# A change to a kernel

A Trainium2 kernel in Tile. Each change is traced through the code before it is run; then its result is given, and at the end why.

## The inputs

From the reference program:

~~~python
D_MODEL = 1024
BATCH = 1
SEQ = 128
DEPTH = 2
DEC_BATCH = 1
DEC_SEQ = 512
PAST_LEN = 128
GRID_W = 64
CONV_W = 512
N_HEADS = 8
HEAD_DIM = 64
ATTN_W = N_HEADS * HEAD_DIM
POOL_W = 512
POOL_SIZES = (2, 4, 8, 16)
POOL_GROUP = POOL_W // len(POOL_SIZES)
N_BRANCH = 3
BRANCH_W = 512
WIN_H_MAX = 8
WIN_W = 16
Q_BLK_W = 16
K_BAND_W = Q_BLK_W + WIN_W
CTX_Q_BLOCK = 128
D_FF = 2816
CONV_K = 3
EPS = 1e-6
IN_W = 3 * CONV_W + 3 * ATTN_W + POOL_W + N_BRANCH * D_MODEL
kernel_name = "hybrid_diffusion_prefix_trunk_step"
F32 = jnp.float32
_drawn_inputs = setup_inputs
def setup_inputs(seed: int = 0) -> dict:
    key = jax.random.key(seed)
    ks = jax.random.split(key, 24)
    nrm = jax.random.normal
    D = D_MODEL
    return {
        "x_prompt": nrm(ks[0], (BATCH, SEQ, D), F32),
        "x_sample": nrm(ks[1], (DEC_BATCH, DEC_SEQ, D), F32),
        "cache_kv": nrm(ks[2], (DEC_BATCH, DEPTH, 2, N_HEADS, PAST_LEN, HEAD_DIM), F32),
        "c": nrm(ks[3], (DEC_BATCH, D), F32),
        "c_ctx": nrm(ks[4], (D,), F32),
        "w_mod": nrm(ks[5], (DEPTH, D, 6 * D), F32) * (0.5 * D ** -0.5),
        "b_mod": nrm(ks[6], (DEPTH, 6 * D), F32) * 0.02,
        "g_norm1": 1.0 + 0.02 * nrm(ks[7], (DEPTH, D), F32),
        "g_norm2": 1.0 + 0.02 * nrm(ks[8], (DEPTH, D), F32),
        "w_in": nrm(ks[9], (DEPTH, D, IN_W), F32) * D ** -0.5,
        "conv_w": nrm(ks[10], (DEPTH, CONV_K, CONV_W), F32) * CONV_K ** -0.5,
        "rpb": nrm(ks[11], (DEPTH, N_HEADS, 2 * WIN_H_MAX - 1, 2 * WIN_W - 1), F32) * 0.1,
        "pool_w": nrm(ks[12], (DEPTH, len(POOL_SIZES), POOL_GROUP, POOL_GROUP), F32) * POOL_GROUP ** -0.5,
        "pool_scale": 1.0 + 0.02 * nrm(ks[13], (DEPTH, POOL_W), F32),
        "w_branch": nrm(ks[14], (DEPTH, N_BRANCH, BRANCH_W, D), F32) * BRANCH_W ** -0.5,
        "w_out": nrm(ks[15], (DEPTH, D, D), F32) * D ** -0.5,
        "ffn_w_up": nrm(ks[16], (DEPTH, D, 2 * D_FF), F32) * D ** -0.5,
        "ffn_conv": nrm(ks[17], (DEPTH, CONV_K, D_FF), F32) * CONV_K ** -0.5,
        "ffn_w_down": nrm(ks[18], (DEPTH, D_FF, D), F32) * D_FF ** -0.5,
        "g_final": 1.0 + 0.02 * nrm(ks[19], (D,), F32),
    }
def setup_inputs(seed=0):
    import zlib
    import numpy as np
    out = dict(_drawn_inputs(seed))
    spreads = {}
    factors = {'cache_kv': 3.418,
     'g_norm1': 2.813,
     'g_norm2': 6.731,
     'rpb': 23.856,
     'pool_scale': 8.0,
     'g_final': 8.174}
    for name, (base, spread) in spreads.items():
        noise = np.random.default_rng([zlib.crc32(name.encode()), seed]).standard_normal(out[name].shape)
        drawn = base * np.exp(spread * noise) if base else spread * noise
        out[name] = __import__('jax').numpy.asarray(drawn.astype(out[name].dtype))
    for name, factor in factors.items():
        out[name] = (out[name] * factor).astype(out[name].dtype)
    return out
~~~

## The kernel

This version passes the check below.

~~~python
from contextlib import ExitStack
import numpy as np
import concourse.bacc as bacc
import concourse.bass as bass
import concourse.tile as tile
from concourse import mybir
from concourse._compat import with_exitstack
from concourse.bass_utils import run_bass_kernel_spmd
F32 = mybir.dt.float32
F32R = mybir.dt.float32r
AF = mybir.ActivationFunctionType
ALU = mybir.AluOpType
P = 128
D = 1024
KD = D // P
L = 2
NLAT = 512
NCTX = 128
N = NLAT + NCTX
HALF = 320
HL = 256
HC = 64
DFF = 2816
KF = DFF // P
EPS = 1e-6
BIG = 1e30
BAND = (0, 8, 24, 32)
VAR = (0, 1, 1, 2)
NTMP = 5
NRAW = 3
NW = 2
NLEAD = 3
SPARE = [(0, 512, ("qk", 10), ("qk", 10)), (512, 1024, ("qk", 10), ("qk", 10))]
KSPARE = (4, 4, 3)
FTAGS = [("yc", 8)] + [("g", 2)] * 2 + [("vm", 9)] * 9 + [("qk", 10)] * 10
VECN = {"b_mod": 48, "g1": 8, "g2": 8, "conv_w": 12, "ffn_conv": 66, "pool_scale": 4, "g_final": 8}
VEC = {}
NVEC = 0
for _name, _n in VECN.items():
    VEC[_name] = NVEC
    NVEC += _n * (1 if _name == "g_final" else 2)
PARTS = ((0, 11), (11, 22))
KSPLIT = (6, 5)
PADW = 644
LAT0, CTX0 = 1, 515
PPW = 672
PLAT0, PCTX0 = 8, 536
def halves(ap, n):
    return ap.rearrange("p (c n) -> p c n", c=2)
@with_exitstack
def hybrid_kernel(ctx: ExitStack, tc: tile.TileContext, a):
    nc = tc.nc
    const = ctx.enter_context(tc.tile_pool(name="const", bufs=1))
    wp = ctx.enter_context(tc.tile_pool(name="wp", bufs=1))
    act = ctx.enter_context(tc.tile_pool(name="act", bufs=1))
    sm = ctx.enter_context(tc.tile_pool(name="sm", bufs=3))
    psm = ctx.enter_context(tc.tile_pool(name="psm", bufs=2, space=bass.MemoryType.PSUM))
    pss = ctx.enter_context(tc.tile_pool(name="pss", bufs=2, space=bass.MemoryType.PSUM))
    dram = ctx.enter_context(tc.tile_pool(name="dram", bufs=1, space=bass.MemoryType.DRAM))
    vecs = const.tile([P, NVEC], F32, name="vecs")
    ident_four = const.tile([P, P + 2], F32, name="ident")
    ident, four = ident_four[:, :P], ident_four[:, P:]
    mask = const.tile([P, 3, 256], F32, name="mask")
    ones = const.tile([P, 1], F32, name="ones")
    nc.vector.memset(ones, 1.0)
    eps = const.tile([P, 1], F32, name="eps")
    nc.vector.memset(eps, EPS)
    def vec(name, l, i, n=1):
        o = VEC[name] + l * VECN[name] + i
        return vecs[:, o:o + n]
    mod = [const.tile([P, 48, 2], F32, name=f"mod{l}") for l in range(L)]
    scale1 = [const.tile([P, 2, 8, 2], F32, name=f"scale1_{l}") for l in range(L)]
    xs = dram.tile([P, KD, N], F32, name="xs")
    count = [0]
    turn = [0]
    mturn = [0]
    busy = [False]
    fturn = [0]
    lows = [None]
    def uid(s):
        count[0] += 1
        return f"{s}_{count[0]}"
    def big(tag, bufs, dt=F32):
        return act.tile([P, N], dt, tag=tag, bufs=bufs, name=uid(tag))
    def tmp(dt=F32, width=N):
        t = act.tile([P, PPW], dt, tag="tmp", bufs=NTMP, name=uid("tmp"))
        return t[:, :width]
    def mmps(own=None):
        mturn[0] += 1
        apart = mturn[0] % 3 == 0 and not busy[0] if own is None else own
        if apart:
            return psm.tile([P, 2, 512], F32, tag="m3", bufs=1, name=uid("m3"))
        return psm.tile([P, 2, 512], F32, tag="mm", name=uid("mm"))
    def smps():
        return pss.tile([P, 512], F32, tag="ps", name=uid("ps"))
    def block(src, n=1024, spare=None):
        raw = wp.tile([P, 1024], F32, tag="raw", bufs=NRAW, name=uid("raw"))
        nc.sync.dma_start(raw[:, :n], src)
        parts = []
        if spare is None:
            hi = wp.tile([P, 1024], F32R, tag="hi", bufs=NW, name=uid("hi"))
            lo = wp.tile([P, 1024], F32R, tag="lo", bufs=NW, name=uid("lo"))
            parts.append((0, n, hi, lo))
        else:
            for c0, c1, th, tl in spare:
                parts.append((c0, c1, big(*th, F32R), big(*tl, F32R)))
        for c0, c1, hi, lo in parts:
            nc.scalar.copy(hi[:, :c1 - c0], raw[:, c0:c1])
            lows[0] = nc.vector.tensor_tensor(lo[:, :c1 - c0], raw[:, c0:c1], hi[:, :c1 - c0].bitcast(F32), ALU.subtract)
        return parts
    def cols(blk, k, w=P):
        for c0, c1, hi, lo in blk:
            if c0 <= k * w < c1:
                return hi[:, k * w - c0:(k + 1) * w - c0], lo[:, k * w - c0:(k + 1) * w - c0]
    def gemm(ps, wts, xt, chunks=(0, 1)):
        n = len(wts)
        def go(k, w, v, first, last):
            for c in chunks:
                nc.tensor.matmul(ps[:, c, :HALF], lhsT=w, rhs=v[:, c * HALF:(c + 1) * HALF], start=first, stop=last)
        for k in range(n):
            go(k, wts[k][0], xt[k][0], k == 0, False)
            go(k, wts[k][0], xt[k][1], False, False)
        for k in range(n):
            go(k, wts[k][1], xt[k][0], False, k == n - 1)
    def split(src, hi, lo):
        nc.scalar.copy(hi, src)
        return nc.vector.tensor_tensor(lo, src, hi.bitcast(F32), ALU.subtract)
    def load_cond():
        out = []
        for name in ("c", "c_ctx"):
            t = act.tile([P, 1152], F32, tag="bm", bufs=2, name=uid("cond"))[:, :D]
            nc.sync.dma_start(t, a[name].to_broadcast([P, D]))
            nc.scalar.activation(t, t, AF.Silu)
            out.append(t)
        return out
    def mod_block(l, i, cond):
        acc = sm.tile([P, 2, 2], F32, tag="macc", name=uid("macc"))
        for hf in range(2):
            turn[0] += 1
            tag, w = (("pt", 768), ("kc", 512), ("pt", 768), ("vca", 512))[turn[0] % 4]
            raw = act.tile([P, w], F32, tag=tag, bufs=2 if tag == "pt" else 1, name=uid("mraw"))[:, :512]
            nc.sync.dma_start(raw, a["w_mod"][l, i, :, hf * 512:(hf + 1) * 512])
            for s in range(2):
                scr = big("yt", 1)
                nc.vector.scalar_tensor_tensor(scr[:, :512], raw, 1.0, cond[s][:, hf * 512:(hf + 1) * 512],
                                               ALU.mult, ALU.mult, accum_out=acc[:, s, hf:hf + 1])
        nc.vector.scalar_tensor_tensor(
            mod[l][:, i, :], acc[:, :, 0], vec("b_mod", l, i), acc[:, :, 1], ALU.add, ALU.add)
    def mod_scale(l, which, k):
        i = (1, 4)[which] * 8 + k
        nc.vector.tensor_scalar(scale1[l][:, which, k, :], mod[l][:, i, :], 1.0,
                                vec(("g1", "g2")[which], l, k), ALU.add, ALU.mult)
    def squares(x, c, n=1):
        acc = None
        for k in range(KD):
            sq = tmp() if n == 2 else act.tile([P, 384], F32, tag="s", bufs=4, name=uid("sq"))[:, :HALF]
            nc.scalar.activation(sq, x[k][:, c * HALF:(c + n) * HALF], AF.Square)
            if acc is None:
                acc = sq
                warm = sm.tile([P, 1], F32, tag="warm", bufs=1, name=uid("warm"))
                nc.scalar.activation(warm, sq[:, 0:1], AF.Sqrt)
            else:
                nc.vector.tensor_tensor(acc, acc, sq, ALU.add)
        return acc
    def rsqrt(st, v, r, t):
        nc.scalar.activation(t, st, AF.Sqrt, bias=eps, scale=1.0 / D)
        nc.vector.tensor_scalar(v, st, 1.0 / D, EPS, ALU.mult, ALU.add)
        nc.vector.reciprocal(r, t)
        nc.vector.scalar_tensor_tensor(t, v, -0.5, r, ALU.mult, ALU.mult)
        nc.vector.tensor_tensor(t, t, r, ALU.mult)
        nc.vector.scalar_tensor_tensor(r, t, 1.5, r, ALU.add, ALU.mult)
    def rstd(x, c, n=1):
        acc = squares(x, c, n)
        st = smps()
        for i in range(n):
            for b, o in enumerate((0, 128, 192)):
                nc.tensor.matmul(st[:, 3 * i + b:3 * i + b + 1], lhsT=acc[:, i * HALF + o:i * HALF + o + P], rhs=ones,
                                 start=True, stop=True)
        v, r, t = (sm.tile([P, 6], F32, tag=f"r{s}", name=uid(f"r{s}"))[:, :3 * n] for s in "vrt")
        rsqrt(st[:, :3 * n], v, r, t)
        out = []
        for i in range(n):
            rb = smps()
            for b, (o, w) in enumerate(((0, 128), (128, 128), (256, 64))):
                nc.tensor.matmul(rb[:, o:o + w], lhsT=r[:, 3 * i + b:3 * i + b + 1].to_broadcast([P, P]),
                                 rhs=ident[:, P - w:], start=True, stop=True)
            out.append(rb)
        return out
    def half_tiles(n=2):
        t = act.tile([P, 768], F32, tag="pt", bufs=2, name=uid("xr"))
        return [t[:, i * HALF:(i + 1) * HALF] for i in range(n)]
    def norm_tile(x, l, which, h, rb, k, c, t, on_pool):
        half = slice(c * HALF, (c + 1) * HALF)
        nc.vector.tensor_tensor(t, rb[:, :HALF], x[k][:, half], ALU.mult)
        sh = mod[l][:, (0, 3)[which] * 8 + k, :]
        sc = scale1[l][:, which, k, :]
        if on_pool:
            nc.gpsimd.tensor_scalar(t[:, :HL], t[:, :HL], sc[:, 0:1], sh[:, 0:1], ALU.mult, ALU.add)
        else:
            nc.scalar.activation(t[:, :HL], t[:, :HL], AF.Identity, bias=sh[:, 0:1], scale=sc[:, 0:1])
        nc.gpsimd.tensor_scalar(t[:, HL:], t[:, HL:], sc[:, 1:2], sh[:, 1:2], ALU.mult, ALU.add)
        split(t, h[k][0][:, half], h[k][1][:, half])
    def norm(x, l, which, h, rb):
        rbs = rb + rstd(x, 1)
        for c in range(2):
            for k in range(KD):
                if k % 2 == 0:
                    ts = half_tiles()
                norm_tile(x, l, which, h, rbs[c], k, c, ts[k % 2], k % 2)
    def pair_tiles(n, tag, bufs):
        return [(big(tag, bufs, F32R), big(tag, bufs, F32R)) for _ in range(n)]
    def lat(t):
        return t.rearrange("p (c n) -> p c n", c=2)[:, :, 0:HL]
    def ctxv(t):
        return t.rearrange("p (c n) -> p c n", c=2)[:, :, HL:HALF]
    def h2(t, w):
        return t.rearrange("p (c n) -> p c n", c=2)
    def proj_in(l, i, h):
        blk = block(a["w_in"][l, i])
        ps = mmps()
        gemm(ps, [cols(blk, k) for k in range(KD)], h)
        return ps
    def lead_block(src, i):
        return block(src(i), spare=SPARE if i >= NW else None)
    def leading(n, src, h):
        pss_ = [mmps() for _ in range(n)]
        blks = [lead_block(src, i) for i in range(n)]
        for c in range(2):
            for b, p in zip(blks, pss_):
                gemm(p, [cols(b, k) for k in range(KD)], h, chunks=(c,))
        return pss_
    def padded():
        t = tmp(width=PADW)
        nc.gpsimd.memset(t[:, 0:1], 0.0)
        nc.gpsimd.memset(t[:, 513:515], 0.0)
        nc.gpsimd.memset(t[:, 643:644], 0.0)
        return t
    def pad_views(t):
        return (h2(t[:, LAT0:LAT0 + NLAT], HL), h2(t[:, CTX0:CTX0 + NCTX], HC))
    def dwconv(t, name, l, i, n):
        acc = tmp(width=PADW)
        w = [vec(name, l, j * n + i) for j in range(3)]
        inner = slice(1, PADW - 1)
        nc.scalar.activation(acc[:, inner], t[:, inner], AF.Copy, scale=w[1])
        nc.vector.scalar_tensor_tensor(acc[:, inner], t[:, 0:PADW - 2], w[0], acc[:, inner], ALU.mult, ALU.add)
        nc.vector.scalar_tensor_tensor(acc[:, inner], t[:, 2:PADW], w[2], acc[:, inner], ALU.mult, ALU.add)
        return acc
    def load_x(src):
        out = []
        for k in range(KD):
            t = big("mx", 8)
            nc.sync.dma_start(t, src[:, k, :])
            out.append(t)
        return out
    def qkv(l, h, first):
        qs, ks = [], []
        def evac_q(ps):
            q = big("qk", 10)
            blocked = q[:, 0:NLAT].rearrange("p (j r i) -> p r j i", j=4, i=16)
            for c in range(2):
                nc.scalar.activation(blocked[:, 4 * c:4 * c + 4],
                                     ps[:, c, 0:HL].rearrange("p (r j i) -> p r j i", j=4, i=16), AF.Copy, scale=-0.125)
            nc.scalar.activation(h2(q[:, NLAT:], HC), ps[:, :, HL:HALF], AF.Copy, scale=-0.125)
            qs.append(q)
        def evac_k(ps):
            t = len(ks)
            kt = big("qk", 10)
            nc.scalar.copy(h2(kt[:, :NLAT], HL), ps[:, :, 0:HL])
            nc.scalar.copy(h2(kt[:, NLAT:], HC), ps[:, :, HL:HALF])
            nc.sync.dma_start(a["o_k"][l, t * P:(t + 1) * P, :], kt[:, NLAT:])
            ks.append(kt)
        for p in first or leading(NLEAD, lambda i: a["w_in"][l, 12 + i], h):
            evac_q(p)
        for t in range(NLEAD, 4):
            evac_q(proj_in(l, 12 + t, h))
        for t in range(4):
            evac_k(proj_in(l, 16 + t, h))
        vps = [mmps() for _ in range(3)]
        for b in range(4):
            blk = block(a["w_v"][l, b])
            for i in range(5):
                o = vps[i // 2][:, i % 2, :]
                tok = slice(i * P, (i + 1) * P)
                for kk in range(2):
                    k = 2 * b + kk
                    wh, wl = cols(blk, kk, 512)
                    xh, xl = h[k]
                    nc.tensor.matmul(o, lhsT=xh[:, tok], rhs=wh, start=(k == 0), stop=False)
                    nc.tensor.matmul(o, lhsT=xh[:, tok], rhs=wl, start=False, stop=False)
                    nc.tensor.matmul(o, lhsT=xl[:, tok], rhs=wh, start=False, stop=(k == KD - 1))
        vn = []
        for i in range(5):
            t = big("mx", 8)
            (nc.scalar.copy if i % 2 else nc.vector.tensor_copy)(t[:, :512], vps[i // 2][:, i % 2, :])
            vn.append(t)
        vb = [[big("vm", 9) for _ in range(2)] for _ in range(4)]
        vc = big("vm", 9)
        nc.sync.dma_start(vc[0:64, :512], vn[2][0:64, :512])
        nc.sync.dma_start(vc[64:128, :512], vn[4][64:128, :512])
        place = ((0, 0), (0, 64), (1, 0), (1, 64), (2, 64), (3, 0), (3, 64), (4, 0))
        for j in range(4):
            for r in range(8):
                ti, po = place[r]
                po += BAND[j]
                nc.sync.dma_start(vb[j][r // 4][(r % 4) * 32:(r % 4) * 32 + 32, :512], vn[ti][po:po + 32, :512])
        nc.sync.dma_start(a["o_v"][l], vc[:, :512])
        return qs, ks, vb, vc
    def softmax(s_ps, w, bias):
        s = act.tile([P, 384], F32, tag="s", bufs=4, name=uid("s"))
        m = sm.tile([P, 1], F32, tag="m", name=uid("m"))
        z = sm.tile([P, 1], F32, tag="z", name=uid("z"))
        if bias is not None:
            nc.vector.tensor_tensor_reduce(s[:, :w], s_ps[:, :w], bias, 1.0, 3e38, ALU.add, ALU.min, accum_out=m)
            src = s[:, :w]
        else:
            nc.vector.tensor_reduce(m, s_ps[:, :w], axis=mybir.AxisListType.X, op=ALU.min)
            src = s_ps[:, :w]
        nc.scalar.activation(s[:, :w], src, AF.Exp, bias=m, scale=-1.0, accum_out=z)
        nc.vector.reciprocal(z, z)
        nc.vector.tensor_scalar(s[:, :w], s[:, :w], z, None, ALU.mult)
        return s
    def attention(l, qs, ks, vb, vc):
        kc = act.tile([P, 512], F32, tag="kc", bufs=1, name=uid("kc"))
        nc.sync.dma_start(kc, a["kc"][l].rearrange("p t n -> p (t n)"))
        vca = act.tile([P, 512], F32, tag="vca", bufs=1, name=uid("vca"))
        nc.sync.dma_start(vca, a["vc"][l])
        ya = []
        todo = []
        def behind(ins):
            if todo:
                with tc.issue_after(ins.ins):
                    todo.pop()()
        def unit(t, j, bms):
            pt = act.tile([P, 768], F32, tag="pt", bufs=2, name=uid("pt")).rearrange("p (b e q) -> p b e q", b=3, e=2)
            sps = mmps(True)
            for e in range(2):
                hs = slice(e * 64, e * 64 + 64)
                kb = ks[t][hs, 0:NLAT].rearrange("p (r w) -> p r w", w=64)[:, :, BAND[j]:BAND[j] + 32]
                nc.tensor.matmul(sps[:, e, 0:256].rearrange("p (r c) -> p r c", c=32),
                                 lhsT=qs[t][hs, j * P:(j + 1) * P], rhs=kb, start=True, stop=True)
            for e in range(2):
                hs = slice(e * 64, e * 64 + 64)
                nc.tensor.matmul(sps[:, e, 256:384], lhsT=qs[t][hs, j * P:(j + 1) * P],
                                 rhs=kc[hs, t * P:(t + 1) * P], start=True, stop=True)
            for e in range(2):
                s = softmax(sps[:, e, :], 384, bms[e][:, VAR[j], :])
                tp = smps()
                for b in range(3):
                    ins = nc.tensor.transpose(tp[:, b * P:(b + 1) * P], s[:, b * P:(b + 1) * P], ident)
                nc.scalar.copy(pt[:, :, e, :], tp[:, :384].rearrange("p (b q) -> p b q", b=3))
                behind(ins)
            def values():
                if j == 0:
                    yts.append(big("yt", 1))
                y = smps()
                for b in range(3):
                    v = vb[j][b] if b < 2 else vca
                    for e in range(2):
                        nc.tensor.matmul(y[e * 64:e * 64 + 64, 0:P], lhsT=v[:, t * P + e * 64:t * P + e * 64 + 64],
                                         rhs=pt[:, b, e, :], start=(b == 0), stop=(b == 2))
                nc.vector.tensor_copy(
                    yts[t].rearrange("p (c n) -> p c n", c=2)[:, :, 0:HL]
                    .rearrange("p c (r w) -> p c r w", w=64)[:, :, :, 16 * j:16 * j + 16],
                    y[:, 0:P].rearrange("p (c r i) -> p c r i", c=2, i=16))
            todo.append(values)
        def context(t):
            pt = act.tile([P, 768], F32, tag="pt", bufs=2, name=uid("pt")).rearrange("p (b e q) -> p b e q", b=3, e=2)
            for e in range(2):
                hs = slice(e * 64, e * 64 + 64)
                sp = smps()
                nc.tensor.matmul(sp[:, 0:P], lhsT=qs[t][hs, NLAT:N], rhs=ks[t][hs, NLAT:N], start=True, stop=True)
                s = softmax(sp, P, None)
                tp = smps()
                ins = nc.tensor.transpose(tp[:, 0:P], s[:, 0:P], ident)
                nc.scalar.copy(pt[:, 0, e, :], tp[:, 0:P])
                behind(ins)
            def values():
                y = smps()
                for e in range(2):
                    nc.tensor.matmul(y[e * 64:e * 64 + 64, 0:P], lhsT=vc[:, t * P + e * 64:t * P + e * 64 + 64],
                                     rhs=pt[:, 0, e, :], start=True, stop=True)
                nc.vector.tensor_copy(ctxv(yts[t]), h2(y[:, 0:P], HC))
                yh, yl = big("qk", 10, F32R), big("qk", 10, F32R)
                split(yts[t], yh, yl)
                ya.append((yh, yl))
            todo.append(values)
        yts = []
        for t in range(4):
            bms = []
            for e in range(2):
                bm = act.tile([P, 1152], F32, tag="bm", bufs=2, name=uid("bm")).rearrange("p (v n) -> p v n", v=3)
                bms.append(bm)
                nc.gpsimd.memset(bm[:, :, 256:384], 0.0)
                nc.sync.dma_start(bm[:, :, 0:256], a["bias"][l, 2 * t + e])
                nc.gpsimd.tensor_tensor(bm[:, :, 0:256], mask, bm[:, :, 0:256], ALU.subtract)
            for j in range(4):
                unit(t, j, bms)
            context(t)
        todo.pop()()
        return ya
    def short_conv(l, t, h):
        if True:
            ps = proj_in(l, 4 + t, h)
            cg = tmp()
            nc.scalar.copy(h2(cg, HALF), ps[:, :, :HALF])
            ps = proj_in(l, 8 + t, h)
            pr = padded()
            for dst, src, g in zip(pad_views(pr), (ps[:, :, 0:HL], ps[:, :, HL:HALF]), (lat(cg), ctxv(cg))):
                nc.vector.tensor_tensor(dst, src, g, ALU.mult)
            cv = dwconv(pr, "conv_w", l, t, 4)
            ps = proj_in(l, t, h)
            y = tmp()
            for dst, src, g in zip((lat(y), ctxv(y)), (ps[:, :, 0:HL], ps[:, :, HL:HALF]), pad_views(cv)):
                nc.vector.tensor_tensor(dst, src, g, ALU.mult)
            yh, yl = big("yc", 8, F32R), big("yc", 8, F32R)
            split(y, yh, yl)
        return yh, yl
    def pool_sums(l, g, h):
        ps = proj_in(l, 24 + g, h)
        pz = tmp(width=PPW)
        nc.gpsimd.memset(pz[:, 0:PLAT0], 0.0)
        nc.gpsimd.memset(pz[:, PLAT0 + NLAT:PCTX0], 0.0)
        nc.gpsimd.memset(pz[:, PCTX0 + NCTX:PPW], 0.0)
        nc.scalar.copy(h2(pz[:, PLAT0:PLAT0 + NLAT], HL), ps[:, :, 0:HL])
        nc.scalar.copy(h2(pz[:, PCTX0:PCTX0 + NCTX], HC), ps[:, :, HL:HALF])
        s, y = tmp(width=PPW), tmp(width=PPW)
        src, step, width = pz, 1, PPW
        for _ in range(g + 1):
            width -= step
            nc.vector.tensor_tensor(s[:, :width], src[:, :width], src[:, step:step + width], ALU.add)
            src, step, s, y = s, step * 2, y, s
        s, y = y, s[:, :N]
        cn = tmp()
        nc.sync.dma_start(cn, a["inv_cnt"][g])
        half = step // 2
        for v, o, n in ((lat, PLAT0, NLAT), (ctxv, PCTX0, NCTX)):
            nc.vector.tensor_tensor(v(y), h2(s[:, o - half:o - half + n], n // 2), v(cn), ALU.mult)
            nc.vector.tensor_tensor(v(y), v(y), h2(pz[:, o:o + n], n // 2), ALU.subtract)
        dh, dl = big("mx", 8, F32R), big("mx", 8, F32R)
        split(y, dh, dl)
        return dh, dl
    def pool_project(l, g, d, pw):
        ps = mmps()
        gemm(ps, [cols(pw, g)], [d])
        y = tmp()
        nc.scalar.activation(h2(y, HALF), ps[:, :, :HALF], AF.Copy, scale=vec("pool_scale", l, g))
        yh, yl = big("vm", 9, F32R), big("vm", 9, F32R)
        split(y, yh, yl)
        return yh, yl
    def aside(ins, side, n):
        with tc.issue_after(ins.ins):
            for f in side[:n]:
                f()
        del side[:n]
    def branch(l, b, h, ys, merged, last=False, side=[]):
        parts = []
        for mp in range(4):
            for mi in range(2):
                m = 2 * mp + mi
                ps = proj_in(l, 28 + 8 * b + m, h)
                if mi == 0:
                    blk = block(a["w_branch"][l, b, mp])
                g = big("g", 2)
                nc.scalar.activation(h2(g, HALF), ps[:, :, :HALF], AF.Sigmoid)
                ps = mmps()
                gemm(ps, [cols(blk, mi * 4 + k) for k in range(4)], ys)
                if b == 0:
                    merged.append(big("mx", 8))
                    ins = nc.vector.tensor_tensor(h2(merged[m], HALF), ps[:, :, :HALF], h2(g, HALF), ALU.mult)
                else:
                    nc.vector.tensor_tensor(h2(g, HALF), ps[:, :, :HALF], h2(g, HALF), ALU.mult)
                    ins = nc.vector.tensor_tensor(merged[m], merged[m], g, ALU.add)
                if last:
                    hi, lo = big("yc", 8, F32R), big("vm", 9, F32R)
                    ins = split(merged[m], hi, lo)
                    parts.append((hi, lo))
                aside(ins, side, 1)
        return parts
    def residual(l, x, ps, m, part, chunks=(0, 1)):
        gt = mod[l][:, part * 8 + m, :]
        lo, hi = chunks[0], chunks[-1] + 1
        xv = h2(x[m], HALF)[:, lo:hi]
        for s, sl in enumerate((slice(0, HL), slice(HL, HALF))):
            ins = nc.vector.scalar_tensor_tensor(xv[:, :, sl], ps[:, lo:hi, sl], gt[:, s:s + 1], xv[:, :, sl],
                                                 ALU.mult, ALU.add)
        return ins
    def project(l, x, get, part, xt, n_last, side=[]):
        for m in range(KD - n_last):
            ps = mmps()
            gemm(ps, get(m), xt)
            aside(residual(l, x, ps, m, part), side, 2)
        if n_last:
            ms = range(KD - n_last, KD)
            blks = {m: get(m, i) for i, m in enumerate(ms)}
            pp = {m: mmps() for m in ms}
            for c in range(2):
                for m in ms:
                    gemm(pp[m], blks[m], xt, chunks=(c,))
                    residual(l, x, pp[m], m, part, chunks=(c,))
                if c == 0:
                    rb = rstd(x, 0)
            return rb
    def ffn_block(src, n=1024):
        fturn[0] += 1
        if fturn[0] % 3:
            return block(src, n)
        y = ("yc", 8)
        return block(src, n, [(0, 512, y, y), (512, n, y, y)])
    def feed_forward(l, x, h):
        lead = leading(NLEAD, lambda i: a["w_up"][l, i], h)
        side = []
        if l + 1 < L:
            cond = load_cond()
            side = mods(l, range(40, 48), cond) + mods(l + 1, range(48), cond)
        for f0, f1 in PARTS:
            gs = []
            for f in range(f0, f1):
                if f < NLEAD:
                    ps = lead[f]
                else:
                    blk = ffn_block(a["w_up"][l, f])
                    ps = mmps()
                    gemm(ps, [cols(blk, k) for k in range(KD)], h)
                u = padded()
                for dst, src in zip(pad_views(u), (ps[:, :, 0:HL], ps[:, :, HL:HALF])):
                    nc.scalar.copy(dst, src)
                cv = dwconv(u, "ffn_conv", l, f, KF)
                nc.scalar.activation(cv[:, 1:PADW - 1], cv[:, 1:PADW - 1], AF.Gelu_apprx_tanh)
                blk = ffn_block(a["w_up"][l, KF + f])
                ps = mmps()
                gemm(ps, [cols(blk, k) for k in range(KD)], h)
                y = tmp()
                for dst, src, g in zip((lat(y), ctxv(y)), (ps[:, :, 0:HL], ps[:, :, HL:HALF]), pad_views(cv)):
                    nc.vector.tensor_tensor(dst, src, g, ALU.mult)
                i = 2 * (f - f0)
                gh, gl = big(*FTAGS[i], F32R), big(*FTAGS[i + 1], F32R)
                ins = split(y, gh, gl)
                gs.append((gh, gl))
                aside(ins, side, 2 if f < f1 - 1 else 0)
            def wdown(m, i=0):
                out = []
                k0 = f0
                spare = iter([("yc", 8)] * 6)
                for n in KSPARE if i else KSPLIT:
                    places = [(0, n * P, next(spare), next(spare))] if i else None
                    src = a["w_down"][l, m, :, k0 * P:(k0 + n) * P]
                    blk = block(src, n * P, places) if f1 == KF and m >= KD - 2 else ffn_block(src, n * P)
                    out += [cols(blk, k) for k in range(n)]
                    k0 += n
                return out
            assert f1 < KF or not side
            rb = project(l, x, wdown, 5, gs, 2 if f1 == KF else 0, side)
        return rb
    def mods(l, idx, cond):
        def do(i):
            def go():
                mod_block(l, i, cond)
                if i // 8 in (1, 4):
                    mod_scale(l, i // 32, i % 8)
            return go
        return [do(i) for i in idx]
    def layer(l, x, rb):
        if l == 0:
            h, first = first_norm(x)
        else:
            first = None
            h = pair_tiles(KD, "h", 16)
            norm(x, l, 0, h, rb)
            for k in range(KD):
                nc.sync.dma_start(xs[:, k, :], x[k])
        qs, ks, vb, vc = qkv(l, h, first)
        ya = attention(l, qs, ks, vb, vc)
        merged = []
        yc, dp = [], []
        busy[0] = True
        for t in range(4):
            dp.append(pool_sums(l, t, h))
            yc.append(short_conv(l, t, h))
        pw = block(a["pool_w"][l], 512)
        yp = [pool_project(l, g, dp[g], pw) for g in range(4)]
        busy[0] = False
        side = []
        if l == 0:
            cond = load_cond()
            side = mods(0, range(16, 40), cond)
        branch(l, 0, h, yc, merged, side=side)
        branch(l, 2, h, yp, merged, side=side)
        mh = branch(l, 1, h, ya, merged, last=True, side=side)
        assert not side
        x = load_x(xs if l else a["x"])
        def wout(m, i=0):
            blk = block(a["w_out"][l, m], spare=SPARE if i >= NW else None)
            return [cols(blk, k) for k in range(KD)]
        rb = project(l, x, wout, 2, mh, NLEAD)
        h = pair_tiles(KD, "h", 16)
        norm(x, l, 1, h, rb)
        return x, feed_forward(l, x, h)
    def first_norm(x):
        rb = act.tile([P, 1152], F32, tag="bm", bufs=2, name=uid("rb"))[:, :N]
        for c, p in enumerate(rstd(x, 0, 2)):
            nc.scalar.copy(rb[:, c * HALF:(c + 1) * HALF], p[:, :HALF])
        h = pair_tiles(KD, "h", 16)
        blks, mm = [], None
        def shifts_scales(g, ps, tp):
            for k in range(KD):
                raw = big(*(("vm", 9) if k % 2 else ("yc", 8)))[:, :512]
                nc.sync.dma_start(raw, a["w_mod0"][g, k])
                j = k % 4 * 32
                mm = nc.tensor.matmul(ps[j:j + 32, :], lhsT=cc[:, k, :], rhs=raw, start=(k < 4), stop=(k >= 4))
            row = tmp(width=512)
            nc.scalar.copy(row, ps)
            for i in range(4):
                nc.tensor.matmul(tp[:, 2 * i:2 * i + 2], lhsT=row[:, i * P:(i + 1) * P], rhs=four, start=True, stop=True)
            for p in (1, 0):
                o = 8 * p + 2 * g
                nc.vector.tensor_tensor(mod[0][:, o:o + 2, :], tp[:, 4 * p:4 * p + 4].rearrange("p (k s) -> p k s", s=2),
                                        vec("b_mod", 0, o, 2).unsqueeze(2).to_broadcast([P, 2, 2]), ALU.add)
            for k in (2 * g, 2 * g + 1):
                mod_scale(0, 0, k)
            return mm
        def tiles(g):
            for k in (2 * g, 2 * g + 1):
                nc.vector.tensor_tensor(x[k], x[k], rb, ALU.mult)
                sh = mod[0][:, k, :]
                sc = scale1[0][:, 0, k, :]
                if k % 2:
                    nc.gpsimd.tensor_scalar(lat(x[k]), lat(x[k]), sc[:, 0:1], sh[:, 0:1], ALU.mult, ALU.add)
                else:
                    nc.scalar.activation(lat(x[k]), lat(x[k]), AF.Identity, bias=sh[:, 0:1], scale=sc[:, 0:1])
                nc.gpsimd.tensor_scalar(ctxv(x[k]), ctxv(x[k]), sc[:, 1:2], sh[:, 1:2], ALU.mult, ALU.add)
                lows[0] = split(x[k], *h[k])
        def lead(g):
            for k in (2 * g, 2 * g + 1):
                for b, p in zip(blks, pss_):
                    hi, lo = cols(b, k)
                    for i, (w, v) in enumerate(((hi, h[k][0]), (hi, h[k][1]), (lo, h[k][0]))):
                        for c in range(2):
                            mm = nc.tensor.matmul(p[:, c, :HALF], lhsT=w, rhs=v[:, c * HALF:(c + 1) * HALF],
                                                  start=k == 0 and i == 0, stop=k == KD - 1 and i == 2)
            return mm
        pair = mmps(True)
        shifts_scales(0, pair[:, 0, :], pair[:, 1, :])
        tiles(0)
        pss_ = [mmps() for _ in range(NLEAD)]
        banks = smps(), smps()
        with tc.issue_after(lows[0].ins):
            for i in range(NLEAD):
                blks.append(lead_block(lambda i: a["w_in"][0, 12 + i], i))
        mm = shifts_scales(1, *banks)
        for g in range(1, 4):
            with tc.issue_after(mm.ins):
                mm = lead(g - 1)
            with tc.issue_after(lows[0].ins):
                tiles(g)
            if g < 3:
                with tc.issue_after(mm.ins):
                    mm = shifts_scales(g + 1, *banks)
        lead(3)
        nc.sync.dma_start(mask, a["mask"])
        return h, pss_
    cc = tmp(width=512)
    nc.vector.memset(cc[:, :256], 0.0)
    cc, cin = cc[:, :256].rearrange("p (k n) -> p k n", n=32), cc[:, 256:272].rearrange("p (k s) -> p k s", s=2)
    nc.sync.dma_start(cin, a["c_cols"])
    nc.scalar.activation(cc[:, :, 0:2], cin, AF.Silu)
    x = load_x(a["x"])
    nc.sync.dma_start(ident_four, a["ident"])
    nc.sync.dma_start(vecs, a["vecs"])
    rb = None
    for l in range(L):
        x, rb = layer(l, x, rb)
    ys = [big("h", 16) for _ in range(KD)]
    rbs = rb + rstd(x, 1)
    for c in range(2):
        half = slice(c * HALF, (c + 1) * HALF)
        for k in range(KD):
            nc.vector.scalar_tensor_tensor(ys[k][:, half], x[k][:, half], vec("g_final", 0, k), rbs[c][:, :HALF],
                                           ALU.mult, ALU.mult)
            nc.sync.dma_start(a["o_y"][:, k, half], ys[k][:, half])
def _blocks(w, n):
    lead, (k, m) = w.shape[:-2], w.shape[-2:]
    w = w.reshape(lead + (k // P, P, m // n, n))
    i = len(lead)
    w = w.transpose(tuple(range(i)) + (i + 2, i + 1, i, i + 3))
    return w.reshape(lead + (m // n, P, k // P * n))
def _vector(v):
    return v.reshape(v.shape[0], -1, P).transpose(0, 2, 1)
def _taps(w):
    return w.reshape(L, 3, -1, P).transpose(0, 3, 1, 2).reshape(L, P, -1)
def _tokens(lat, ctx):
    both = np.concatenate([lat.reshape(2, HL, D), ctx.reshape(2, HC, D)], axis=1).reshape(N, D)
    return both.T.reshape(KD, P, N).transpose(1, 0, 2)
def _window_index():
    j = np.array([0, 1, 3])
    cs = np.clip(j * 16 - 8, 0, 32)
    qc = j[:, None] * 16 + np.arange(16)
    kc = cs[:, None] + np.arange(32)
    start = np.clip(qc - 8, 0, 48)
    valid = (kc[:, None, :] >= start[:, :, None]) & (kc[:, None, :] < start[:, :, None] + 16)
    dc = np.clip(kc[:, None, :] - qc[:, :, None] + 15, 0, 30)
    dr = np.arange(8)[None, :] - np.arange(8)[:, None] + 7
    shape = (8, 16, 3, 8, 32)
    dr = np.broadcast_to(dr[:, None, None, :, None], shape)
    dc = np.broadcast_to(dc.transpose(1, 0, 2)[None, :, :, None, :], shape)
    valid = np.broadcast_to(valid.transpose(1, 0, 2)[None, :, :, None, :], shape)
    return dr.reshape(P, 3, 256), dc.reshape(P, 3, 256), np.where(valid, 0.0, BIG).astype(np.float32).reshape(P, 3, 256)
def _inv_counts():
    out = np.zeros((4, N), np.float32)
    for g, w in enumerate((2, 4, 8, 16)):
        cnt = []
        for n in (NLAT, NCTX):
            t = np.arange(n)
            cnt.append(np.clip(t - w // 2 + w, 0, n) - np.clip(t - w // 2, 0, n))
        inv = [(np.float32(1) / c.astype(np.float32)).reshape(2, -1) for c in cnt]
        out[g] = np.concatenate(inv, axis=1).reshape(N)
    return np.broadcast_to(out[:, None, :], (4, P, N))
def kernel(x_prompt, x_sample, cache_kv, c, c_ctx, w_mod, b_mod, g_norm1, g_norm2, w_in, conv_w, rpb, pool_w,
           pool_scale, w_branch, w_out, ffn_w_up, ffn_conv, ffn_w_down, g_final):
    x_prompt, x_sample, cache_kv, rpb, w_branch = (np.asarray(t) for t in (x_prompt, x_sample, cache_kv, rpb, w_branch))
    w_in = np.asarray(w_in)
    dr, dc, mask = _window_index()
    v0 = 3 * 512 + 2 * 512
    ins = {
        "x": _tokens(x_sample[0], x_prompt[0]),
        "c": np.asarray(c).reshape(1, D),
        "c_ctx": np.asarray(c_ctx).reshape(1, D),
        "w_mod": np.asarray(w_mod).transpose(0, 2, 1).reshape(L, 48, P, D),
        "w_mod0": np.asarray(w_mod)[0, :, :2 * D].reshape(KD, P, 2, 4, 256).transpose(3, 0, 1, 2, 4).reshape(4, KD, P, 512),
        "c_cols": np.stack([np.asarray(c).reshape(KD, P).T, np.asarray(c_ctx).reshape(KD, P).T], axis=2),
        "vecs": np.concatenate(
            list(_vector(np.asarray(b_mod))) + list(_vector(np.asarray(g_norm1))) + list(_vector(np.asarray(g_norm2)))
            + list(_taps(np.asarray(conv_w))) + list(_taps(np.asarray(ffn_conv))) + list(_vector(np.asarray(pool_scale)))
            + [_vector(np.asarray(g_final).reshape(1, D))[0]], axis=1),
        "w_in": _blocks(w_in, P),
        "w_v": w_in[:, :, v0:v0 + 512].reshape(L, 4, 2, P, 512).transpose(0, 1, 3, 2, 4).reshape(L, 4, P, 1024),
        "w_branch": _blocks(w_branch, P).reshape(L, 3, 4, 2, P, 512).transpose(0, 1, 2, 4, 3, 5).reshape(L, 3, 4, P, 1024),
        "w_out": _blocks(np.asarray(w_out), P),
        "w_up": _blocks(np.asarray(ffn_w_up), P),
        "w_down": _blocks(np.asarray(ffn_w_down), P),
        "pool_w": np.asarray(pool_w).transpose(0, 2, 1, 3).reshape(L, P, 512),
        "kc": cache_kv[0, :, 0].transpose(0, 1, 3, 2).reshape(L, 4, P, P).transpose(0, 2, 1, 3),
        "vc": cache_kv[0, :, 1].transpose(0, 2, 1, 3).reshape(L, P, 512),
        "bias": rpb[:, :, dr, dc],
        "mask": mask,
        "inv_cnt": _inv_counts(),
        "ident": np.concatenate([np.eye(P), np.tile(np.eye(32)[:, :2], (4, 1))], axis=1).astype(np.float32),
    }
    outs = {"o_y": (P, KD, N), "o_k": (L, 512, P), "o_v": (L, P, 512)}
    nc = bacc.Bacc("TRN2", target_bir_lowering=False, num_devices=1)
    arrays, aps = {}, {}
    for name, v in ins.items():
        v = np.ascontiguousarray(v)
        arrays["in_" + name] = v
        aps[name] = nc.dram_tensor("in_" + name, v.shape, mybir.dt.from_np(v.dtype), kind="ExternalInput").ap()
    for name, shape in outs.items():
        aps[name] = nc.dram_tensor(name, shape, F32, kind="ExternalOutput").ap()
    with tile.TileContext(nc) as tc:
        hybrid_kernel(tc, aps)
    r = run_bass_kernel_spmd(nc, [arrays], core_ids=[0]).results[0]
    y = r["o_y"].transpose(2, 1, 0).reshape(2, HALF, D)
    y_sample = np.ascontiguousarray(y[:, :HL]).reshape(1, NLAT, D)
    y_prompt = np.ascontiguousarray(y[:, HL:]).reshape(1, NCTX, D)
    k = r["o_k"].reshape(L, 8, 64, NCTX).transpose(0, 1, 3, 2)
    v = r["o_v"].reshape(L, NCTX, 8, 64).transpose(0, 2, 1, 3)
    kv = np.ascontiguousarray(np.stack([k, v], axis=1))[None]
    return y_prompt, y_sample, kv
~~~

## The check

Each version is built for the chip and then run in the instruction-level simulator with its race detector on. The run must end, and the outputs must be finite and agree with the reference within bounds. A version can fail by a data race, a semaphore race, a deadlock, NaN or inf, wrong values, a read of memory that it has not written, or a refusal by the build. The simulator fills memory that was never written with NaN and refuses most reads of bytes that still belong to an earlier tile. Tile gives a tile its slot at its first write; tiles of one tag take their slots in the order in which the code first writes them, while other ready work may be reordered; a deadlock over slots is found when the kernel is built. The race detector takes semaphore waits and drains, with what follows from them, as order. Queue order serves between TensorE's matmuls and transposes, except in the row-tile case below; on another engine it does not order a compute instruction's write after an earlier compute instruction's read, whatever the distance. It also counts as data races, when nothing orders them, two engines on one PSUM bank and 32-partition quadrant, reads included; two matmuls from different row tiles of one tiling mode into one bank and quadrant; and two Pool instructions in which different Q7 cores both read or both write the same 16 partitions, the cores being counted from each operand's start partition. A wait on an engine's compute instruction covers its earlier compute instructions. Most reads of SBUF or PSUM bytes last written under another tensor's name are refused, padding included.

## Change 1, to the kernel above

~~~diff
--- before.py
+++ after.py
@@ -452,9 +452,11 @@
             for f in side[:n]:
                 f()
         del side[:n]
-    def branch(l, b, h, ys, merged, last=False, side=[]):
+    def branch(l, b, h, ys, merged, last=False, side=[], between=None):
         parts = []
         for mp in range(4):
+            if between:
+                between(mp)
             for mi in range(2):
                 m = 2 * mp + mi
                 ps = proj_in(l, 28 + 8 * b + m, h)
@@ -577,13 +579,13 @@
             dp.append(pool_sums(l, t, h))
             yc.append(short_conv(l, t, h))
         pw = block(a["pool_w"][l], 512)
-        yp = [pool_project(l, g, dp[g], pw) for g in range(4)]
+        yp = []
         busy[0] = False
         side = []
         if l == 0:
             cond = load_cond()
             side = mods(0, range(16, 40), cond)
-        branch(l, 0, h, yc, merged, side=side)
+        branch(l, 0, h, yc, merged, side=side, between=lambda g: yp.append(pool_project(l, g, dp[g], pw)))
         branch(l, 2, h, yp, merged, side=side)
         mh = branch(l, 1, h, ya, merged, last=True, side=side)
         assert not side
~~~

### Trace

1. Hunk 1: `branch` gains `between=None` and calls `between(mp)` before each pair of output blocks. Hunk 2: `yp` starts empty, and `pool_project(l, g, dp[g], pw)` for g = 0..3 runs from branch 0 at mp = 0..3. Touched: lifetimes of `pw` (tags "hi"/"lo", bufs NW=2) and `dp` ("mx"), new "vm" tiles, and the order and tag of `mmps()` calls, since `busy[0]` is now False when they run.

2. Values of `yp`: the lambda appends g = mp in order, with `l`, `dp` and `pw` fixed during the call. Branch 2 reads `yp` after four appends, so the list is complete. Closed by `branch(l, 2, h, yp, ...)` standing after branch 0.

3. "mx" has 8 slots. `dp` holds 8 tiles; `merged.append(big("mx", 8))` needs one at m=0 and one at m=1. pool_project(0) has by then read dp[0] and freed two. Each later mp frees two and takes two, so the balance holds.

4. `pw = block(a["pool_w"][l], 512)` has no spare, so it sits in one "hi" and one "lo" slot until pool_project(3) has read it. Does that leave enough for branch 0? Per mp the weight blocks are P(even) from `proj_in`, W from `block(a["w_branch"]...)`, then P(odd). W is read by both gemms of the pair. With `pw` pinned, P(even) takes the other slot and frees it after its gemm, and W takes it. P(odd) then finds both slots held: `pw` and W. It starts only if W's second gemm or pool_project(3) runs ahead of it.

5. Running ahead is limited by PSUM tags: "mm" has two slots, "m3" one, and within a tag first writes follow code order. `mturn[0] % 3 == 0` selects m3. Let a be mturn at the start of an mp: pool is a+1, proj even a+2, gemm even a+3, proj odd a+4, gemm odd a+5. The odd gemm can overtake the blocked odd projection only if their tags differ, which fails exactly when a is a multiple of 3.

6. Count for layer 0: pair 1, `pss_` 2..4, last q 5, k 6..9, `vps` 10..12, attention units 13..28, four trips of pool_sums plus short_conv (4 calls each) 29..44. So a = 44 at mp=0. Proj m=1 is 48 (m3), gemm m=1 is 49 (mm): 49 may precede 48, W is released, P gets its slot. mp=1: a = 49, proj m=3 is 53 (mm), gemm is 54 (m3); it escapes too.

7. mp=2: a = 54, proj m=5 is 58 and gemm m=5 is 59, both mm, so 59 waits behind 58. But pool_project(3) is call 60, in m3, behind only 57, whose data is ready. Its matmuls can go early and release `pw`, and P gets that slot. Layer 0 therefore has a way through if the scheduler takes ready work out of order.

8. Count on to layer 1. Branch 0 ends at 64, branches 2 and 1 at 96, w_out project at 104, `leading` in the FFN 107. Part 0: three f with one call, eight with two, 19 calls, 126; its project 134. Part 1: 22 calls, 156; its project 164. Layer 1: leading 167, last q 168, k 172, `vps` 175, attention 191, pool and conv loop 207.

9. So a = 207, a multiple of 3, at mp=0. Calls: pool 0 is 208 (mm), proj m=0 209 (mm), gemm m=0 210 (m3), proj m=1 211 (mm), gemm m=1 212 (mm), pool 1 213 (m3), pool 2 218 (mm). Proj m=1's block needs a "hi" slot. One is held by W until the matmuls of 212, which cannot first-write an mm tile before 211. The other is held by `pw` until pool_project(3). Pool 1 (213) may go early, but pool 2 (218) is mm and queues behind 211.

10. Could pool 3 alone matter? It is call 223 (mm), also behind 211, and `pw` needs every reader finished. Call 211 needs the block, the block needs 212 or 218 and 223, and all of those need 211. The cycle is closed, with no spare place because `proj_in` calls `block(a["w_in"][l, i])` with spare None. A scheduler that did not overtake at all would stick sooner, in layer 0.

11. Other places: "vm" in branch 0: by then the vb and vc tiles are all read, so eight `yp` tiles fit in 9. `tmp` use is one tile per projection. `aside` edges go to `ins` of earlier work only and do not force pool projections.

12. Weighing: no operand, value or race fault appears; the slot cycle on "hi"/"lo" with `pw` pinned is certain by layer 1, mp=0, on any order Tile may choose. The forecast is a deadlock found when the kernel is built.

Verdict before the run: it deadlocks (chance of passing: 4 in 100).

### Result

The version deadlocked.

~~~text
DeadlockException: Deadlock detected!
Tile hi_2339_13876 (needed by I-13878, InstTensorCopy from kernel.py::108) is waiting for a slot of tag 'hi' of pool 'wp' (bufs=2); all of that tag's slots are held by hi_2322_13767, hi_2333_13841.
Tile raw_2359_14061 (needed by I-14062, InstDMACopy from kernel.py::98) is waiting for a slot of tag 'raw' of pool 'wp' (bufs=3); all of that tag's slots are held by raw_2338_13874, raw_2349_13971, raw_2353_14026.
If the tiles on a line above must be live at the same time, raise bufs= for their tag or give some of them another tag.
  line 759, in kernel: with tile.TileContext(nc) as tc:
~~~

## Trying a fix

Steps 9 and 10 found it: counting names gives hi_2322 as `pw`, hi_2333 as W, hi_2339 as projection m=1's block. raw_2338 feeds hi_2339; raw_2359 merely queues behind. `pw` must leave "hi"/"lo"; "qk" has two slots beside `ya`'s eight.

~~~diff
--- before.py
+++ after.py
@@ -579,5 +579,5 @@
             dp.append(pool_sums(l, t, h))
             yc.append(short_conv(l, t, h))
-        pw = block(a["pool_w"][l], 512)
+        pw = block(a["pool_w"][l], 512, [(0, 512, ("qk", 10), ("qk", 10))])
         yp = []
         busy[0] = False
~~~

The weight pair gets the two "qk" slots that q and k leave after attention; `ya` holds eight until branch 1, so ten of ten are used, and nothing else first-writes "qk" before pool_project(3). "hi" and "lo" then serve only W and the projections. "mx" swaps two for two and "vm" needs eight of nine. Code order has a free slot at every step, so no cycle remains. The 512 columns fit a 640-wide tile. The full "qk" tag is the main risk. Chance of passing: 93 in 100.

The patched version passed the check.

The run confirms that moving the `pw` pair to the last two "qk" slots ends the deadlock, with no race or wrong value reported; the patched version was not run on a chip. It cures the fault for the check and gives up no part of the change, only the spare "qk" slots until `pool_project(3)`. Raising NW to 3 would also give the tags a slot more, but it adds 8 KiB per partition. By the printed shapes the SBUF pools already take about 207.5 KiB, and the Trainium skill's page "SBUF — State Buffer" gives about 208 KiB as usable.

## Why change 1 failed

The deciding rule is the check's: tiles of one tag are first written in code order, so ready work cannot overtake a blocked projection when its own PSUM tile has the same tag. A two-slot weight tag then cannot spare a slot for `pw` across branch 0. In the passing kernel all four `pool_project` calls stood before `branch(l, 0, ...)`, so `pw` could be released before any block of the branch needed its slot.

On a chip. The build stops while the instructions are being ordered, so no program exists and nothing reaches a chip.

The trace in hindsight. The trace's forecast of a deadlock was right. Steps 8 to 10 decided it: the recount gives 207 at layer 1's branch 0, with 211, 212, 218 and 223 all "mm". The message settles what step 7 left open. Its hi names for `pw` and W lie 11 apart, which fits layer 1; in layer 0 `load_cond` would add two names between them. So layer 0 did get through by overtaking. Steps 3 and 11, on "mx" and "vm", hold on recount, and the patched version passed with no second fault behind the first.

To carry over. When a change delays the last reader of a weight block past the allocation of further blocks of the same tag, list who holds each slot and check whether each releasing matmul must queue, through its PSUM tag's first-write order, behind the very matmul that waits for the slot. Where the tag depends on a running counter such as `mturn`, count it for every layer, since one layer may get through and the next not.
